# A change to a kernel

A Trainium2 kernel in raw Bass for eight cores. Each change is traced through the code before it is run; then its result is given, and at the end why.

## The inputs

From the reference program:

~~~python
D_MODEL = 2048
BATCH = 8
SEQ = 2048
DEPTH = 2
N_A_LAYERS = DEPTH // 2
N_B_LAYERS = DEPTH - N_A_LAYERS
NH_A = 8
DK_A = D_MODEL // 2 // NH_A
DV_A = D_MODEL // NH_A
QK_A = NH_A * DK_A
V_A = NH_A * DV_A
CONV_A = 4
CHUNK = 64
A_IN_COLS = 2 * QK_A + 3 * V_A + 2 * NH_A
NH_B = 16
DH_B = 128
W_B = NH_B * DH_B
QBLOCK = 128
ALPHA = (2.0 * DEPTH) ** 0.25
BETA = (8.0 * DEPTH) ** -0.25
LN_EPS = 1e-5
kernel_name = "yoco_mlstm_stickbreaking_hybrid"
def setup_inputs(seed: int = 0) -> dict:
    key = jax.random.key(seed)
    ks = jax.random.split(key, 16)
    f32 = jnp.float32
    nrm = lambda k, shape: jax.random.normal(k, shape, f32)
    x = nrm(ks[0], (BATCH, SEQ, D_MODEL))
    a_w_in = nrm(ks[1], (N_A_LAYERS, D_MODEL, A_IN_COLS)) * D_MODEL ** -0.5
    i_bias = 0.1 * nrm(ks[2], (N_A_LAYERS, NH_A))
    f_bias = jnp.linspace(3.0, 6.0, NH_A, dtype=f32)[None, :] + 0.1 * nrm(ks[3], (N_A_LAYERS, NH_A))
    a_gate_b = jnp.concatenate([i_bias, f_bias], axis=-1)
    a_conv_w = nrm(ks[4], (N_A_LAYERS, CONV_A, 2 * QK_A)) * CONV_A ** -0.5
    a_conv_b = 0.01 * nrm(ks[5], (N_A_LAYERS, 2 * QK_A))
    a_head_g = 1.0 + 0.02 * nrm(ks[6], (N_A_LAYERS, V_A))
    a_w_out = nrm(ks[7], (N_A_LAYERS, V_A, D_MODEL)) * (V_A ** -0.5) * BETA
    a_ln_g = 1.0 + 0.02 * nrm(ks[8], (N_A_LAYERS, D_MODEL))
    a_ln_b = 0.02 * nrm(ks[9], (N_A_LAYERS, D_MODEL))
    kv_w = nrm(ks[10], (D_MODEL, 2 * W_B)) * D_MODEL ** -0.5
    b_w_in = nrm(ks[11], (N_B_LAYERS, D_MODEL, 2 * W_B)) * D_MODEL ** -0.5
    b_w_out = nrm(ks[12], (N_B_LAYERS, W_B, D_MODEL)) * (W_B ** -0.5) * BETA
    b_ln_g = 1.0 + 0.02 * nrm(ks[13], (N_B_LAYERS, D_MODEL))
    b_ln_b = 0.02 * nrm(ks[14], (N_B_LAYERS, D_MODEL))
    return {"x": x, "a_w_in": a_w_in, "a_gate_b": a_gate_b, "a_conv_w": a_conv_w, "a_conv_b": a_conv_b,
            "a_head_g": a_head_g, "a_w_out": a_w_out, "a_ln_g": a_ln_g, "a_ln_b": a_ln_b,
            "kv_w": kv_w, "b_w_in": b_w_in, "b_w_out": b_w_out, "b_ln_g": b_ln_g, "b_ln_b": b_ln_b}
~~~

## The kernel

This version passes the check below. Parts that the changes do not touch are left out, as marked.

~~~python
import contextlib
import math
import numpy as np
import concourse.bass as bass
import concourse.mybir as mybir
from concourse.bass_utils import run_bass_kernel_spmd
F32 = mybir.dt.float32
BF16 = mybir.dt.bfloat16
AF = mybir.ActivationFunctionType
ALU = mybir.AluOpType
AX = mybir.AxisListType
S = 2048
D = 2048
KC = 16
NT = 16
# ... lines 16 to 18 left out
ALPHA = (2.0 * 2) ** 0.25
# ... lines 20 to 22 left out
K = 1024
SCALE = 128.0 ** -0.5
STRETCH = [(0, (0,)), (1, (1, 0)), (2, (2, 1)), (2, (0,)), (3, (3, 2)), (3, (1, 0))]
# ... lines 26 to 29 left out
def lane(n):
    g, i = divmod(n, 4)
    h, s = divmod(g, 6)
    gq, sbs = STRETCH[s]
    diag = sbs[0] == gq
    last = (i + 1) * 128 if diag else 512
    parts = [(b, 512 * p, last if p == len(sbs) - 1 else 512) for p, b in enumerate(sbs[::-1])]
    return h, s, gq, i, diag, parts, parts[-1][1] + parts[-1][2]
FZ0 = [0]
for _n in range(NST):
    FZ0.append(FZ0[-1] + len(lane(_n)[5]))
def avs(g):
    return 10 * (g // 6) + AVN[g % 6] if g >= 0 else 0
class Plan:
    def __init__(self):
        self.ev = []
        self.qk = []
        self.qkord = {}
        self.qkbank = []
# ... lines 49 to 54 stand in the diff
        self.yst = {"A": {}, "B": {}}
        self.uses = {}
        self.gbank, self.vbank, self.slot, self.slotof = [], [], {}, {}
        self.busy, self.ring, self.slots = {}, 0, 19
        self.build()
    def e(self, *a):
        self.ev.append(a)
    def nth(self, slot):
        self.uses[slot] = self.uses.get(slot, 0) + 1
        return 16 * self.uses[slot]
    def bank(self):
        self.ring += 1
        return (self.ring - 1) % 7
    def qk_block(self, h, w, tb, first=False):
        j = len(self.qk)
        self.qk.append((h, w, tb))
        self.qkord[h, w, tb] = j
        self.qkbank.append(self.bank() if first else 3)
        for c in range(0, KC, 4):
            self.e("qk", j, c, c + 4)
            if c + 4 < KC:
                yield None
        self.e("qkx", j)
        self.pend.append(j)
        if tb == 3 and 2 <= h < NH_A - 2:
            self.pieces[:0] = [("ldqk", h + 2, w, p) for p in range(2)]
        yield None
    def flush_silu(self):
        while self.pend:
            j = self.pend.pop(0)
            self.sil.append(j)
# ... lines 86 to 90 left out
    def g_tile(self, m, first=False):
        self.gbank.append(self.bank() if first else (1, 7)[m % 2])
        for c in range(0, KC, 4):
            self.e("g", m, c, c + 4)
            if c + 4 < KC:
                yield None
        self.slot[m] = x = min(y for y in range(self.slots) if y not in self.busy)
        self.busy[x] = m
        self.slotof.setdefault(x, []).append(m)
        self.e("gx", m)
        yield None
    def v_tile(self, m, first=False):
        self.vbank.append(self.bank() if first else 2)
        for c in range(0, KC, 8):
            self.e("v", m, c, c + 8)
            if c + 8 < KC:
                yield None
        self.e("vx", m)
        yield None
    def gv_stream(self):
        for m in range(NT, NN):
            if m % NT == 0:
                self.e("hgs", m // NT)
            yield from self.g_tile(m)
            yield from self.v_tile(m)
            if m % NT == 0 and m // NT + 1 < NH_A:
                self.e("ldhg", m // NT + 1)
            if m % NT == NT - 1:
                if m // NT + 2 < NH_A:
                    self.pieces += [("ldg", m // NT + 2, p) for p in range(12)]
                if m // NT == 6:
                    self.pieces += [("ldwoa", 2, -1, p) for p in range(8)]
    def free_slots(self, low):
        return max((self.slotof[x][-1] for x in self.slotof if x >= low), default=-1) if not any(x >= low for x in self.busy) else None
    def qk_stream(self):
        for h in range(2, NH_A):
            for tb in range(4):
                for w in range(2):
                    yield from self.qk_block(h, w, tb)
        self.pieces += [("ldwoa", 3, -1, p) for p in range(8)]
    def drip(self):
        if self.pieces:
# ... lines 133 to 173 stand in the diff
        if q % 4 == 3:
# ... lines 175 to 181 stand in the diff
            self.yst[X][t, hf] = (q, f"{X}y{i}{hf}{q}", self.nth(f"{X}y{i}{hf}{q}"))
        self.e("fin", X, t, hf)
        if X == "A" and hf == 1:
            self.xtp.append(t)
    def ldx(self, X, t):
        o = self.out[X]
        if t >= NT or t <= o["loaded"] or t > o["maxx"]:
            return
        o["loaded"] = t
        for hf in range(2):
            xq = o["xq"] if X == "A" else o["q"]
            slot = f"{X}x{t % 3}{hf}{xq}"
            self.xld[X][t, hf] = (xq, slot, self.nth(slot))
        self.e("ldx", X, t)
    def ld_mid(self, t):
        if t < NT and t > self.midl:
            self.midl = t
            self.e("ldmid", t)
    def try_load(self):
        p = self.gst["loaded"] + 1
        if p < 8 and p // 2 <= self.gst["done"] and p - 3 <= self.gst["used"]:
            self.gst["loaded"] = p
            self.e("midg", p)
            self.try_load()
    def pull(self, X, n):
        for _ in range(n):
# ... lines 208 to 213 left out
    def proj_stream(self):
        late = None
        for h in range(NH_B):
            order = [(k, tb) for k in range(2) for tb in range(4)] + [(k, tb) for tb in range(4) for k in (2, 3)]
            if h == 0:
                order = [(0, 0), (1, 0), (0, 1), (1, 1), (0, 2), (1, 2), (0, 3), (1, 3)] + order[8:]
            elif h == NH_B - 1:
                order = [(0, 0), (1, 0), (0, 1), (1, 1), (2, 0), (3, 0), (2, 1), (3, 1),
                         (0, 2), (1, 2), (0, 3), (1, 3), (2, 2), (3, 2), (2, 3), (3, 3)]
            for x, (k, tb) in enumerate(order):
                j = len(self.pj)
                self.pj.append((h, "KQVZ"[k], tb))
                self.pjbank.append(self.pbank[j % len(self.pbank)])
                for c in range(0, KC, 4):
                    self.e("pj", j, c, c + 4)
                    if c == 0 and late is not None:
# ... lines 230 to 233 left out
                    if c + 4 < KC:
                        yield None
# ... lines 236 to 238 left out
                if k == 3:
                    self.gates.append(4 * h + tb)
# ... lines 241 to 247 left out
                if h == NH_B - 1:
# ... lines 249 to 254 left out
                    if k == 3 and tb == 2:
                        self.ldx("B", 0)
                        self.ldx("B", 1)
                    if k == 3 and tb == 3:
                        self.feeds += [("ldlnb", p) for p in range(4)]
                yield None
    def feed(self):
        if self.feeds:
            self.e(*self.feeds.pop(0))
        elif self.spare:
            self.e(*self.spare.pop(0))
    def bpull(self, n):
        for _ in range(n):
            if next(self.bstream, "end") == "end":
                self.bleft = 0
                return
            self.bleft -= 1
    def build(self):
        e = self.e
        self.out = {X: dict(banks=[1, 2, 3, 7] if X == "A" else [4, 5, 6], ev=None, fin=[], defer=False, loaded=-1,
                            maxx=0 if X == "A" else NT, q="sp", xq="pool") for X in "AB"}
        self.xtp, self.midl, self.pieces = [], -1, []
        self.gst = {"done": -1, "loaded": 1, "used": -1}
        self.live = {X: self.out_stream(X) for X in "AB"}
        self.left = {"A": 15, "B": 0}
# ... lines 280 to 282 left out
        for tb in range(4):
# ... lines 284 to 287 left out
            else:
# ... lines 289 to 291 left out
                for x, (h, w) in enumerate(heads):
                    for _ in self.qk_block(h, w, tb, True):
                        pass
                    if x:
                        was = self.pend.pop(0)
                        self.sil.append(was)
                        e("silu", was)
# ... lines 299 to 331 left out
        for n in range(NN + 1):
# ... lines 333 to 342 left out
            else:
                assert not self.pieces
                self.opfill("A", 1)
# ... lines 346 to 353 left out
            else:
                self.opfill("A", 4 if n < NN else 3)
# ... lines 356 to 368 left out
            if n >= NN - 2 and n < NN:
                self.opfill("A", 1)
            if n % 4 == 3 and (n + 5) // 4 < 32:
                e("ktr", (n + 5) // 4)
            for nb in list(woa):
                low, start = woa[nb]
                if n >= start and self.free_slots(low) is not None:
                    self.pieces += [("ldwoa", nb, self.free_slots(low), p) for p in range(8)]
                    self.slots = low
                    del woa[nb]
            if n == 120:
                self.ld_mid(0)
                self.ldx("A", 0)
            if n == 125:
                e("ldln", "A")
        e("oc", NN - 1)
        assert not woa and given == 672
        self.bleft, self.bstream, self.gates, self.feeds, self.spare = 64 * NH_B, self.proj_stream(), [], [], []
        self.pbank = [4, 5, 1, 2, 3, 6]
        self.out["A"]["banks"] = [1, 2, 3, 7, 6, 4, 5]
        self.out["A"]["maxx"] = NT
        for u in range(4):
            for p in range(4):
                e("ldwr", u, p)
                self.pull("A", 15)
        self.pull("A", 100000)
        e("xt", self.xtp.pop(0))
# ... lines 396 to 400 left out
    def cross(self):
        e = self.e
        oB = self.out["B"]
        oB["defer"], oB["q"] = True, "pool"
        cost = lambda n: 0.0031 * lane(n)[6] + 0.45
        mm = lambda cols: cols / 2400 + 0.0025
        head = sum(cost(n) for n in range(24))
        own = sum(2 * mm(w) for n in range(24) for _, _, w in lane(n)[5])
        rate = (64 * 4 * mm(512) + own) / head
        t_dve, t_pe, goal = 0.0, 0.0, 0.0
        due, mixes, stores = [], [], []
        def fill(upto):
            nonlocal t_pe
            while t_pe < upto:
                if self.bleft:
                    self.bpull(1)
                elif self.left["B"]:
                    self.opfill("B", 1)
                    self.feed()
                else:
                    break
                t_pe += 4 * mm(512)
            t_pe = max(t_pe, upto)
        def av(g, p):
            nonlocal t_pe
            e("av", g, p)
            parts = lane(4 * g + 3)[5]
# ... lines 428 to 434 stand in the diff
        def store(z):
            e("store", z)
            if z >= 60:
                self.gst["done"] = z - 60
                self.try_load()
                self.left["B"] += 64
        def fz(n):
            nonlocal t_pe
            e("fz", n)
            t_pe += sum(mm(w) for _, _, w in lane(n)[5])
        now, gated = 0, {}
        def settle():
            nonlocal stores, mixes
            for z in stores:
                store(z)
            stores = []
            while mixes and now >= mixes[0][1] and now > gated.get(mixes[0][0], now):
                mix(mixes.pop(0)[0])
        fz(0)
        for n in range(NST):
            now = n
            h, s, gq, i, diag, parts, w = lane(n)
            if n:
                e("car", n - 1)
# ... lines 459 to 465 stand in the diff
                z = self.gates.pop(0)
                gated[z] = n
                e("gate", z, n - 1)
            e("sn", n)
# ... lines 470 to 476 stand in the diff
                due += [(n // 4, p, t_dve) for p in range(len(parts))]
            fill(goal)
        e("sb", NST - 1)
        while due or mixes or stores:
            now += 1
            settle()
            self.opfill("B", 8)
            if due:
                av(*due.pop(0)[:2])
        oB["banks"] = [4, 5, 0, 1, 2, 6]
        oB["defer"], oB["q"] = False, "sp"
        self.pull("B", 100000)
SEMS = """
cst pools constants are written
iv vectors constants are written
u ACT copies of q/k blocks, three each and two in the last token block
qk PE has a q/k block in its bank
# ... lines 494 to 499 left out
g PE has an o/z tile in its bank
ge ACT has the tanh and silu of an o/z tile
gt DVE has an o/z tile's product
vp PE has a v tile in its bank
ve ACT has a v tile in VX
# ... lines 505 to 516 left out
pj PE has a cross projection block in its bank
# ... lines 518 to 531 left out
{_x}om PE has an output block in its bank
{_x}ev DVE steps of output blocks, two each
# ... lines 534 to 536 left out
{_x}fin DVE steps of half output tiles, two each
# ... lines 538 to 541 left out
        self.eng, self.sem, self.seen = eng, sem, {}
    def wait_ge(self, name, v):
        if v > self.seen.get(name, 0):
            self.seen[name] = v
            self.eng.wait_ge(self.sem(name), v)
def build():
# ... lines 548 to 550 left out
    xT_in = dt_in("xT", [4, 128, KC, 512])
    a_qk = dt_in("a_qk", [16, 128, KC, 128])
    a_qk0 = dt_in("a_qk0", [4, 128, 4, 512])
    a_hg = dt_in("a_hg", [1, D])
    a_g = dt_in("a_g", [NH_A, 128, KC, 512])
    a_v = dt_in("a_v", [NH_A, 128, KC, 256])
    a_gi = dt_in("a_gi", [128, KC, 16])
    a_par = dt_in("a_par", [128, 80])
    a_gate_b = dt_in("a_gate_b", [1, 16])
    a_wo = dt_in("a_wo", [4, 128, KC, 512])
    a_ln_g = dt_in("a_ln_g", [1, D])
    a_ln_b = dt_in("a_ln_b", [1, D])
    b_wp = dt_in("b_wp", [64, 128, KC, 128])
    b_wo = dt_in("b_wo", [4, 128, KC, 512])
# ... lines 565 to 567 left out
    mid_a = nc.dram_tensor("mid_a", [NT, 128, KC, 128], BF16).ap()
    mid_b = nc.dram_tensor("mid_b", [8, 128, KC, 256], BF16).ap()
    plan = Plan()
    with contextlib.ExitStack() as es:
        M = es.enter_context(nc.sbuf_tensor("M", [128, 207 * 512], BF16))
        PS = [es.enter_context(nc.psum_tensor(f"PS{i}", [128, 512], F32)) for i in range(8)]
        sems = {}
        def sem(name):
            if name not in sems:
                sems[name] = es.enter_context(nc.semaphore("s_" + name))
            return sems[name]
# ... lines 579 to 581 left out
        def mv(lo, cols, dt=BF16):
            nb = cols * (2 if dt == BF16 else 4)
            ap = M[:, lo // 2:(lo + nb) // 2]
# ... lines 585 to 593 left out
        def w16(lo, cols):
            return mv(lo, KC * cols).rearrange("p (c n) -> p c n", c=KC)
# ... lines 596 to 599 left out
        MV = [al(2, F32) for i in range(2)]
# ... lines 601 to 606 left out
        XTv = mv(0, 4 * KC * 512).rearrange("p (b c j) -> p b c j", b=4, c=KC)
# ... lines 608 to 633 left out
        WGI = al(KC * 16).rearrange("p (c n) -> p c n", c=KC)
# ... lines 635 to 665 left out
        A = [mv((105 + 2 * i) * K, 1024) for i in range(4)] + [al(1024)]
# ... lines 667 to 672 left out
        MID0 = mv(0, 2 * KC * 256).rearrange("p (b c n) -> p b c n", b=2, c=KC)
        SCR = {"A": [[mv(lo, D // 2, F32) for lo in los] for los in
                     ((176 * K, 180 * K), (160 * K, 164 * K), (184 * K + 512, 188 * K + 512))],
               "B": [[mv(lo * K, D // 2, F32) for lo in los] for los in ((32, 36), (40, 44), (64, 79))]}
        LNG = {"A": mv(88 * K, D, F32), "B": mv(48 * K, D, F32)}
        LNB = {"A": mv(96 * K, D, F32), "B": mv(56 * K, D, F32)}
# ... lines 679 to 685 left out
        pjord = {p: j for j, p in enumerate(plan.pj)}
# ... lines 687 to 692 left out
        silord = {j: x for x, j in enumerate(plan.sil)}
# ... lines 694 to 696 left out
        def tensor():
            pe, P_ = Engine(nc.tensor, sem), nc.tensor
            held = {}
            def take(bank, kind, x):
                was, y = held.get(bank, (None, 0))
                held[bank] = (kind, x)
                if was == "qk":
                    pe.wait_ge("u", ucum[y + 1])
                elif was == "ca":
                    pe.wait_ge("ca", y)
                elif was == "g":
                    pe.wait_ge("ge", y + 1)
                elif was == "v":
                    pe.wait_ge("ve", y + 1)
                elif was == "sc":
                    pe.wait_ge("stm", y + 1)
                elif was == "num":
                    pe.wait_ge("oa", 6 * y + 5)
# ... lines 715 to 721 stand in the diff
                    else:
                        pe.wait_ge("pk", kqvs[y])
                elif was == "fz":
                    pe.wait_ge("us", y + 1)
                elif was == "mix":
                    pe.wait_ge("mx", y + 1)
            def xt_in(tb, c):
                pe.wait_ge(f"d_xt{c // 4 % 2}" if tb == 0 else f"d_xt{c // 8}", 16 * (c // 8 + 1) if tb == 0 else 32 + 16 * tb)
            def qk(j, lo, hi):
                h, w, tb = plan.qk[j]
                s = (2 * h + w) % 4
                bank = plan.qkbank[j]
                if lo == 0:
                    take(bank, "qk", j)
                    if h >= 2:
                        pe.wait_ge(f"d_wqk{s}", 32 * (h // 2))
                for c in range(lo, hi):
# ... lines 739 to 741 left out
                    mm = P_.matmul(PS[bank][:, :], lhsT=WQK[s][:, c, :], rhs=XTv[:, tb, c, :],
                                   start=(c == 0), stop=(c == KC - 1))
                if hi == KC:
                    mm.then_inc(sem("qk"), 1)
            def gif(tb):
                pe.wait_ge("d_wgi", 16)
                for t in range(4 * tb, 4 * tb + 4):
                    for c in range(KC):
                        xt_in(tb, c)
                        mm = P_.matmul(PS[7][:, t * 16:(t + 1) * 16],
                                       lhsT=XTv[:, tb, c, (t % 4) * 128:(t % 4 + 1) * 128],
                                       rhs=WGI[:, c, :], start=(c == 0), stop=(c == KC - 1))
# ... lines 754 to 771 left out
            def g(m, lo, hi):
                h, t = m // NT, m % NT
                bank = plan.gbank[m]
                if lo == 0:
                    take(bank, "g", m)
                    if h:
                        pe.wait_ge(f"d_wag{h % 2}", 128 * ((h + 1) // 2))
                for c in range(lo, hi):
                    if h == 0:
                        pe.wait_ge(f"d_g0{c // 4 % 2}", 16 * (c // 8 + 1))
                    mm = P_.matmul(PS[bank][:, :], lhsT=XTv[:, t // 4, c, (t % 4) * 128:(t % 4 + 1) * 128],
                                   rhs=WAG[h % 2][:, c, :], start=(c == 0), stop=(c == KC - 1))
                if hi == KC:
                    mm.then_inc(sem("g"), 1)
            def v(m, lo, hi):
                h, t = m // NT, m % NT
                bank = plan.vbank[m]
                if lo == 0:
                    take(bank, "v", m)
                    if h:
                        pe.wait_ge(f"d_wav{h % 2}", 64 * ((h + 1) // 2))
                for c in range(lo, hi):
                    if h == 0:
                        pe.wait_ge(f"d_v0{c // 8}", 16)
                    mm = P_.matmul(PS[bank][:, 0:256], lhsT=XTv[:, t // 4, c, (t % 4) * 128:(t % 4 + 1) * 128],
                                   rhs=WAV[h % 2][:, c, :], start=(c == 0), stop=(c == KC - 1))
                if hi == KC:
# ... lines 799 to 804 left out
                P_.matmul(PS[0][:, 0:128], lhsT=KT[:, b, sl], rhs=QT[:, b, sl], start=True, stop=True).then_inc(sem("sc"), 1)
            def st(n):
                h, t, b, sl, col = blk(n)
                nb = 4 + n % 2
                take(nb, "num", n)
                pe.wait_ge("stm", n + 1)
                pe.wait_ge("ve", n + 1)
                pe.wait_ge("iv", 2)
                mm = P_.matmul(PS[nb][:, 0:257], lhsT=STM[n % 2], rhs=VX[plan.slot[n]], start=True, stop=(t == 0))
                if t > 0:
                    pe.wait_ge("cb", sts(n - 1))
                    mm = P_.matmul(PS[nb][:, 0:257], lhsT=QT[:, b, sl], rhs=CB, start=False, stop=True)
                mm.then_inc(sem("num"), 1)
                if t < NT - 1:
                    take(6, "st", n)
                    pe.wait_ge("kp", n + 1)
# ... lines 821 to 827 stand in the diff
                        pe.wait_ge(f"d_midl{t % 2}", 16 * (t // 2 + 1))
                        pe.wait_ge(f"d_woa{nb}", 128)
                    else:
                        pe.wait_ge(f"d_midg{t // 2 % 3}", 16 * (t // 6 + 1) + (64 if t // 2 % 3 < 2 else 0))
                        pe.wait_ge("mx", 61)
                for c in range(lo, hi):
                    if X == "A":
# ... lines 835 to 841 stand in the diff
                        lhsT = MIDG[t // 2 % 3][:, c, (t % 2) * 128:(t % 2 + 1) * 128]
                        rhs = WOB[4 * nb + c // 4][:, c % 4, :]
                    mm = P_.matmul(PS[bank][:, :], lhsT=lhsT, rhs=rhs, start=(c == 0), stop=(c == KC - 1))
                if hi == KC:
                    mm.then_inc(sem(X + "om"), 1)
            def pj(j, lo, hi):
                h, kind, tb = plan.pj[j]
                u = 4 * h + "KQVZ".index(kind)
                bank = plan.pjbank[j]
                if lo == 0:
                    take(bank, "pj", j)
                    pe.wait_ge(f"d_wr{u % 4}", 64 * (u // 4 + 1))
                    for p in range(2):
                        pe.wait_ge(f"d_x1t{p}", 16 * (2 * tb + 2))
                for c in range(lo, hi):
                    mm = P_.matmul(PS[bank][:, :], lhsT=WR[u % 4][:, c, :], rhs=XTv[:, tb, c, :],
                                   start=(c == 0), stop=(c == KC - 1))
                if hi == KC:
                    mm.then_inc(sem("pj"), 1)
            def fz(n):
                h, _, gq, i, diag, parts, w = lane(n)
                pe.wait_ge("pk", kqvs[pjord[h, "Q", gq]])
                for p, (b, lo, wp) in enumerate(parts):
# ... lines 865 to 867 left out
                    P_.matmul(PS[f % 3][:, 0:wp], lhsT=QTb[gq][h % 2][:, i * 128:(i + 1) * 128],
                              rhs=KTb[b][h % 2][:, 0:wp], start=True, stop=True).then_inc(sem("zf"), 1)
            def av(g, p):
                h, s, gq, _, diag, parts, _ = lane(4 * g + 3)
                z, b = 4 * h + gq, parts[p][0]
                bank = (3, 7)[z % 2]
                first, own = p == 0 and s != 3 and s != 5, diag and p == len(parts) - 1
                if first:
                    take(bank, "mix", z)
# ... lines 877 to 879 left out
                for j in range(4):
                    f0 = j * 128 if own else 0
                    mm = P_.matmul(PS[bank][:, f0:512], lhsT=VVb[b][h % 2][:, j, :], rhs=AT[:, ATJ[s] + 4 * p + j, f0:512],
# ... lines 883 to 885 left out
            own = dict(qk=qk, gif=gif, gate2=gate2, gate3=gate3, gate4=gate4, gate5=gate5, g=g, v=v, sc=sc,
                       st=st, om=om, pj=pj, fz=fz, av=av)
            for name, *a in plan.ev:
                if name in own:
                    own[name](*a)
        def scalar():
            ac, A_ = Engine(nc.scalar, sem), nc.scalar
            def qkx(j):
                h, w, tb = plan.qk[j]
                bank, u, hl = plan.qkbank[j], j % 2, (2 * h + w) % 4
# ... lines 896 to 903 left out
                A_.copy(out=UB[u][:, 3:515], in_=PS[bank][:, :]).then_inc(sem("u"), 1)
                if tb < 3:
                    ac.wait_ge("u", ucum[j] + 1)
                    A_.copy(out=HALO[:, hl, :], in_=PS[bank][:, 509:512]).then_inc(sem("u"), 1)
# ... lines 908 to 932 left out
            def vx(m):
# ... lines 934 to 937 left out
                elif y >= 0:
                    ac.wait_ge("num", y + 1)
                A_.copy(out=VX[x][:, 0:256], in_=PS[plan.vbank[m]][:, 0:256]).then_inc(sem("ve"), 1)
# ... lines 941 to 960 left out
            def norm(X, t):
                p = t % 2
                if X == "B" and t == NT - 1:
                    return
                ac.wait_ge(X + "nrs", 2 * t + 2)
                for hf in range(2):
                    seg = SCR[X][t % 3][hf]
                    A_.activation(out=seg, in_=seg, func=AF.Identity, bias=LS[p][:, 3:4],
                                  scale=LS[p][:, 1:2]).then_inc(sem(X + "xn"), 1)
            def fin(X, t, hf):
                if X == "A":
# ... lines 972 to 975 left out
                    A_.copy(out=XB[t % 2][:, hf * 1024:(hf + 1) * 1024], in_=SCR[X][t % 3][hf]).then_inc(sem("Axb"), 1)
            def px(j):
                h, kind, tb = plan.pj[j]
                bank = plan.pjbank[j]
# ... lines 980 to 982 left out
                if kind == "Z":
                    z = 4 * h + tb
                    ac.wait_ge("mx", z - NSZ + 1)
                    A_.activation(out=SZ[z % NSZ], in_=PS[bank][:, :], func=AF.Sigmoid)
                    ac.wait_ge("sz", z)
                    A_.copy(out=ZC, in_=PS[bank][:, :]).then_inc(sem("sg"), 1)
                elif kind == "V":
# ... lines 990 to 992 left out
                    A_.copy(out=VT[tb % 2], in_=PS[bank][:, :]).then_inc(sem("pk"), 1)
                elif kind == "K":
                    ac.wait_ge("zf", 40 * (h - 1))
                    A_.copy(out=KTb[tb][h % 2], in_=PS[bank][:, :]).then_inc(sem("pk"), 1)
                else:
                    ac.wait_ge("zf", 40 * (h - 1) + (4, 12, 24, 0)[tb])
                    A_.copy(out=QTb[tb][h % 2], in_=PS[bank][:, :]).then_inc(sem("pk"), 1)
            def fz(n):
                parts, w = lane(n)[5:]
                for p, (b, lo, wp) in enumerate(parts):
# ... lines 1003 to 1007 left out
            def car(n):
                s, gq, i = lane(n)[1:4]
                w = lane(n)[6]
                if s in (2, 4):
                    ac.wait_ge("sn", n + 1)
                    A_.copy(out=CAR[gq - 2][:, i:i + 1], in_=P[n % 2][:, 1024 - w:1025 - w]).then_inc(sem("car"), 1)
            def crossinit():
                ac.wait_ge("ci", 3)
            own = dict(qkx=qkx, silu=silu, gate1=gate1, gate5=gate5, gx=gx, vx=vx, kp=kp, st=st, ob=ob, norm=norm,
                       fin=fin, px=px, fz=fz, car=car, crossinit=crossinit)
            for name, *a in plan.ev:
                if name in own:
                    own[name](*a)
        def vector():
# ... lines 1022 to 1032 left out
            def qkx(j):
# ... lines 1034 to 1040 left out
                V.tensor_scalar(out=ACC[u], in0=UB[u][:, 3:515], scalar1=wk(3), scalar2=PRT[:, 64 + ch:65 + ch],
                                op0=ALU.mult, op1=ALU.add).then_inc(sem("acc"), 1)
                for x, k in enumerate((2, 1, 0)):
                    ve.wait_ge("acc", 4 * j + 1 + x)
                    V.scalar_tensor_tensor(out=ACC[u], in0=UB[u][:, k:k + 512], scalar=wk(k), in1=ACC[u],
                                           op0=ALU.mult, op1=ALU.add).then_inc(sem("acc"), 1)
# ... lines 1047 to 1062 left out
            def gate4():
# ... lines 1064 to 1066 left out
                V.tensor_scalar(out=hv(SD0)[:, :, 2:17], in0=th(PS[7][0:1, 128:256])[:, :, 0:15],
                                scalar1=-1.0, scalar2=None, op0=ALU.mult).then_inc(sem("cv"), 1)
# ... lines 1069 to 1075 left out
                V.tensor_tensor(out=ROW[:, 3, :], in0=ROW[:, 3, :], in1=ROW[:, 2, :], op=ALU.subtract).then_inc(sem("cv"), 1)
            def gate5():
                ve.wait_ge("cp", 6)
                ve.wait_ge("ca", 2)
                V.tensor_tensor(out=TMP, in0=AA, in1=PS[7][:, 0:128], op=ALU.subtract).then_inc(sem("cv"), 1)
                V.tensor_tensor(out=BP, in0=BP, in1=PS[7][:, 0:128], op=ALU.subtract).then_inc(sem("cv"), 1)
                ve.wait_ge("ca", 4)
                V.tensor_scalar(out=FL, in0=FL, scalar1=1e18, scalar2=None, op0=ALU.min).then_inc(sem("cv"), 1)
            def gx(m):
                p, x = m % 2, plan.slot[m]
                ve.wait_ge("ge", m + 1)
                V.scalar_tensor_tensor(out=GT[x], in0=GT[x], scalar=1.0, in1=GZ[p],
                                       op0=ALU.add, op1=ALU.mult).then_inc(sem("gt"), 1)
            def sc(n):
# ... lines 1090 to 1093 left out
                V.scalar_tensor_tensor(out=STM[n % 2], in0=PS[0][:, 0:128], scalar=WW[:, col:col + 1],
                                       in1=MASKC, op0=ALU.mult, op1=ALU.mult).then_inc(sem("stm"), 1)
            def st(n):
# ... lines 1097 to 1103 left out
                else:
                    ve.wait_ge("ca", 5)
                    ve.wait_ge("c32", sts(n) - 1)
                    V.scalar_tensor_tensor(out=C32, in0=C32, scalar=DB[:, col:col + 1], in1=PS[6][:, 0:257],
                                           op0=ALU.mult, op1=ALU.add).then_inc(sem("c32"), 1)
            def oa(n):
                h, t, b, sl, col = blk(n)
                p, nb = n % 2, 4 + n % 2
                ss = lambda i: SS[p][:, i:i + 1]
                ve.wait_ge("num", n + 1)
                V.bn_stats(out=BST[p], in_=PS[nb][:, 0:256]).then_inc(sem("oa"), 1)
                ve.wait_ge("cv", 14)
                V.tensor_scalar(out=ss(4), in0=PS[nb][:, 256:257], scalar1=-1.0, scalar2=FL[:, col:col + 1],
                                op0=ALU.mult, op1=ALU.max).then_inc(sem("oa"), 1)
                ve.wait_ge("oa", 6 * n + 2)
                V.tensor_scalar(out=ss(0), in0=PS[nb][:, 256:257], scalar1=ss(4), scalar2=RT_EPS,
                                op0=ALU.max, op1=ALU.mult).then_inc(sem("oa"), 1)
                V.bn_aggr(out=BMV[p], in_=BST[p]).then_inc(sem("oa"), 1)
                ve.wait_ge("oa", 6 * n + 4)
                ve.wait_ge("mk", n - 1)
                ve.wait_ge("gm", n + 1)
                V.scalar_tensor_tensor(out=HB[p], in0=PS[nb][:, 0:256], scalar=BMV[p][:, 0:1], in1=GT[plan.slot[n]],
                                       op0=ALU.subtract, op1=ALU.mult).then_inc(sem("oa"), 1)
# ... lines 1127 to 1145 stand in the diff
                V.tensor_scalar(out=ls(2), in0=MV[p][:, 0:1], scalar1=-1.0, scalar2=None, op0=ALU.mult)
                V.tensor_scalar(out=ls(0), in0=MV[p][:, 1:2], scalar1=LN_EPS, scalar2=None, op0=ALU.add).then_inc(sem(X + "nm"), 1)
            def fin(X, t, hf):
                f = 2 * t + hf
# ... lines 1150 to 1160 stand in the diff
                                               op0=ALU.mult, op1=ALU.add).then_inc(sem("Bfin"), 1)
                    return
                ve.wait_ge(X + "xn", f + 1)
                ve.wait_ge(f"d_{X}ln", 32 if X == "A" else 64)
                V.tensor_tensor(out=seg, in0=seg, in1=LNG[X][:, hs], op=ALU.mult).then_inc(sem(X + "fin"), 1)
                ve.wait_ge(X + "fin", 2 * f + 1)
                V.tensor_tensor(out=seg, in0=seg, in1=LNB[X][:, hs], op=ALU.add).then_inc(sem(X + "fin"), 1)
            def crossinit():
                for q in range(NT):
                    for hf in range(2):
                        _, slot, v = plan.yst["A"][q, hf]
                        ve.wait_ge("d_" + slot, v)
                for p in range(2):
                    ve.wait_ge(f"d_x1t{p}", 128)
                ve.wait_ge("Axb", 32)
                V.memset(ZZ, 0.0)
# ... lines 1177 to 1183 left out
            def cars(n):
                h, s = divmod(n // 4, 6)
                return 8 * h + (0, 0, n % 4 + 1, 4, n % 4 + 5, 8)[s]
            def sn(n):
                h, s, gq, i, diag, parts, w = lane(n)
# ... lines 1189 to 1191 left out
                else:
                    ve.wait_ge("car", cars(n - 4))
                    init, d1 = CAR[gq - 2][:, i:i + 1], ZZ[:, 0:1].broadcast_to([128, w + 1])
# ... lines 1195 to 1198 left out
                V.tensor_tensor_scan(out=rev(P[n % 2], 1024 - w, 1025), data0=rev(U[n % 2], 1024 - w, 1025), data1=d1,
                                     initial=init, op0=ALU.mult, op1=ALU.max).then_inc(sem("sn"), 1)
            def sb(n):
# ... lines 1202 to 1204 left out
                V.tensor_tensor(out=A[n % NA][:, 0:w], in0=P[n % 2][:, 1025 - w:1025], in1=P[n % 2][:, 1024 - w:1024],
                                op=ALU.subtract).then_inc(sem("sb"), 1)
            def mix(z):
                h, gq = divmod(z, 4)
                ve.wait_ge("av", avs(6 * h + (0, 1, 3, 5)[gq]))
                ve.wait_ge("sz", z + 1)
                if h == NH_B - 1 and gq == 0:
# ... lines 1212 to 1217 left out
                V.tensor_tensor(out=dst, in0=two(PS[(3, 7)[z % 2]][:, :]), in1=two(SZ[z % NSZ][:, :]), op=ALU.mult).then_inc(sem("mx"), 1)
            own = dict(qkx=qkx, gate1=gate1, gate2=gate2, gate3=gate3, gate4=gate4, gate5=gate5, gx=gx, sc=sc, st=st,
                       oa=oa, ev=ev, norm=norm, fin=fin, crossinit=crossinit, sn=sn, sb=sb, mix=mix)
            for name, *a in plan.ev:
                if name in own:
                    own[name](*a)
        def load_x(q, X, t):
            for hf in range(2):
                _, slot, v = plan.xld[X][t, hf]
                if t >= 3:
                    _, yslot, yv = plan.yst[X][t - 3, hf]
                    q.wait_ge("d_" + yslot, yv)
                    if X == "A":
                        q.wait_ge("Axb", 2 * (t - 3) + hf + 1)
                if X == "B":
                    q.wait_ge("pj", pjord[NH_B - 1, "Z", 2] + 1)
                    if t == 2:
                        q.wait_ge("zf", 40 * (NH_B - 1))
                        q.wait_ge("av", 10 * (NH_B - 1))
                        for tb in range(4):
                            q.wait_ge(f"d_vt{tb}", 256)
                    _, yslot, yv = plan.yst["A"][t, hf]
                    q.wait_ge("d_" + yslot, yv)
                elif t == 0:
                    q.wait_ge("silu", 64)
                elif t <= 2:
                    q.wait_ge("num", NN)
                    q.wait_ge("oa", 6 * NN)
                    q.wait_ge("mk", NN)
                    q.wait_ge("gt", NN)
                    q.wait_ge("st", sts(NN - 1))
                q.eng.dma_start(out=SCR[X][t % 3][hf], in_=(x_in if X == "A" else y_out)[t * 128:(t + 1) * 128, hf * 1024:(hf + 1) * 1024]).then_inc(sem("d_" + slot), 16)
        def store_y(q, X, t, hf):
# ... lines 1251 to 1257 stand in the diff
            q.wait_ge(X + "fin", 2 * (2 * t + hf) + 2)
            if X == "B":
                _, xslot, xv = plan.xld["B"][t, hf]
                q.wait_ge("d_" + xslot, xv)
            q.eng.dma_start(out=y_out[t * 128:(t + 1) * 128, hf * 1024:(hf + 1) * 1024], in_=SCR[X][t % 3][hf]).then_inc(sem("d_" + slot), 16)
        def gpsimd():
            po, G = Engine(nc.gpsimd, sem), nc.gpsimd
            G.memset(ONE32, 1.0).then_inc(sem("cst"), 1)
            po.wait_ge("cst", 1)
            G.affine_select(out=ID32, in_=ONE32, pattern=[[1, 128]], compare_op=ALU.is_equal, fill=0.0, base=0,
                            channel_multiplier=-1).then_inc(sem("cst"), 1)
            G.affine_select(out=MASKC, in_=ONE32, pattern=[[1, 128]], compare_op=ALU.is_ge, fill=0.0, base=0,
                            channel_multiplier=-1).then_inc(sem("cst"), 1)
            def ldqk(h, w, p):
                s, c = (2 * h + w) % 4, slice(8 * p, 8 * p + 8)
                po.wait_ge("qk", plan.qkord[h - 2, w, 3] + 1)
# ... lines 1274 to 1287 left out
            WQ0 = mv(112 * K, 4 * KC * 128).rearrange("p (s n) -> p s n", s=4)
# ... lines 1289 to 1315 left out
            def hgs(h):
                po.wait_ge(f"d_hg{h % 2}", 16 * (h // 2 + 1))
                G.tensor_scalar(out=HGR[h % 2], in0=HGR[h % 2], scalar1=0.5, scalar2=None, op0=ALU.mult).then_inc(sem("hg"), 1)
            def gx(m):
# ... lines 1320 to 1322 left out
                G.tensor_tensor(out=GT[x], in0=GT[x], in1=HGR[h % 2], op=ALU.mult).then_inc(sem("gm"), 1)
# ... lines 1324 to 1328 left out
            def ldwoa(nb, n, p):
                if nb == 0:
# ... lines 1331 to 1333 left out
                if nb < 2:
# ... lines 1335 to 1337 left out
                elif nb == 3:
                    po.wait_ge("qk", 64)
                elif nb == 2:
                    po.wait_ge("g", 112)
                c = slice(2 * p, 2 * p + 2)
                G.dma_start(out=WOA[nb][:, c, :], in_=a_wo[nb][:, c, :]).then_inc(sem(f"d_woa{nb}"), 16)
            def norm(X, t):
# ... lines 1345 to 1348 left out
                G.tensor_tensor(out=LS[p][:, 3:4], in0=LS[p][:, 2:3], in1=LS[p][:, 1:2], op=ALU.mult).then_inc(sem(X + "nrs"), 1)
# ... lines 1350 to 1363 left out
            def gate(z, after):
                po.wait_ge("sg", z + 1)
                po.wait_ge("sb", after)
                G.tensor_tensor(out=SZ[z % NSZ], in0=SZ[z % NSZ], in1=ZC, op=ALU.mult).then_inc(sem("sz"), 1)
            def ldwob(i, p):
                nb, q = i // 4, i % 4
                if i < 11:
                    po.wait_ge("ci", 3)
                    po.wait_ge("Aom", 64)
                    G.dma_start(out=WOB[i][:, p, :], in_=b_wo[nb][:, q * 4 + p, :]).then_inc(sem("d_wob0"), 16)
                else:
                    po.wait_ge("pj", pjord[(NH_B - 1, "Z", 1) if i == 15 else (NH_B - 1, "KQVZ"[i - 11], 3)] + 1)
                    G.dma_start(out=WOB[i][:, p, :], in_=b_wo[nb][:, q * 4 + p, :]).then_inc(sem(f"d_wob{nb}"), 16)
            def stored(g, hs):
                for h in hs:
                    z = 4 * h + g
                    po.wait_ge(f"d_ms{z % 3}", 16 * (ms_before(z) + 1))
            def ldlnb(p):
                po.wait_ge("pj", len(plan.pj))
                hs = slice(1024 * (p % 2), 1024 * (p % 2) + 1024)
                G.dma_start(out=(LNG, LNB)[p // 2]["B"][:, hs], in_=(b_ln_g, b_ln_b)[p // 2][:, hs].partition_broadcast(128)).then_inc(sem("d_Bln"), 16)
# ... lines 1385 to 1403 left out
            def ldx(X, t):
                if plan.xld[X][t, 0][0] == "pool":
                    load_x(po, X, t)
            def fin(X, t, hf):
                if plan.yst[X][t, hf][0] == "pool":
                    store_y(po, X, t, hf)
            own = dict(hgs=hgs, gx=gx, oa=oa, ldg=ldg, ldqk=ldqk, ldwoa=ldwoa, norm=norm, ldwr=ldwr, gate=gate, ldwob=ldwob, preload=preload, ldlnb=ldlnb,
                       midg=midg, ldx=ldx, ldmid=ldmid, fin=fin)
            for name, *a in plan.ev:
                if name in own:
                    own[name](*a)
        def sync():
# ... lines 1416 to 1436 left out
            def ldx(X, t):
                if plan.xld[X][t, 0][0] == "sp":
                    load_x(sp, X, t)
            def ldln(X):
                sp.wait_ge("g", NN)
                Q.dma_start(out=LNG[X], in_=a_ln_g.partition_broadcast(128)).then_inc(sem(f"d_{X}ln"), 16)
                Q.dma_start(out=LNB[X], in_=a_ln_b.partition_broadcast(128)).then_inc(sem(f"d_{X}ln"), 16)
            def fin(X, t, hf):
                if plan.yst[X][t, hf][0] == "sp":
# ... lines 1446 to 1457 left out
            def sb(n):
# ... lines 1459 to 1461 left out
                Q.dma_start_transpose(out=AT[:, ATJ[s]:ATJ[s] + w // 128, i * 128:(i + 1) * 128], in_=A[n % NA][:, 0:w]).then_inc(sem(f"d_tr{n % NA}"), 16)
            def store(z):
                h, gq = divmod(z, 4)
                if h == NH_B - 1 and gq == 0:
                    return
                sp.wait_ge("mx", z + 1)
                Q.dma_start(out=mid_b[2 * gq:2 * gq + 2, :, h, :].rearrange("b p n -> p b n"),
                            in_=MS[z % 3].rearrange("p (b n) -> p b n", b=2)).then_inc(sem(f"d_ms{z % 3}"), 16)
            own = dict(ldhg=ldhg, ktr=ktr, mt=mt, oc=oc, ldx=ldx, ldln=ldln, fin=fin, xt=xt, vt=vt, sb=sb, store=store)
            for name, *a in plan.ev:
                if name in own:
                    own[name](*a)
            for X in "AB":
                for t in range(NT):
                    for hf in range(2):
                        _, slot, v = plan.yst[X][t, hf]
# ... lines 1478 to 1489 left out
def _tiles(w, n):
    k, cols = w.shape
    return np.ascontiguousarray(w.reshape(KC, 128, cols // n, n).transpose(2, 1, 0, 3))
def kernel(**inputs):
# ... lines 1494 to 1524 left out
    for i in range(8):
        xt = np.ascontiguousarray(x[i].reshape(4, 512, KC, 128).transpose(0, 3, 2, 1))
        maps.append(dict(w, x=np.ascontiguousarray(x[i]), xT=xt))
    res = run_bass_kernel_spmd(nc, maps, core_ids=list(range(8)))
    return np.stack([r["y"] for r in res.results], axis=0)
~~~

## The check

Each version is built for the chip and then run in the instruction-level simulator with its race detector on. The run must end, and the outputs must be finite and agree with the reference within bounds. A version can fail by a data race, a semaphore race, a deadlock, NaN or inf, wrong values, a read of memory that it has not written, or a refusal by the build. The simulator fills memory that was never written with NaN and refuses most reads of bytes that still belong to an earlier tile. The race detector takes semaphore waits and drains, with what follows from them, as order. Queue order serves between TensorE's matmuls and transposes, except in the row-tile case below; on another engine it does not order a compute instruction's write after an earlier compute instruction's read, whatever the distance. It also counts as data races, when nothing orders them, two engines on one PSUM bank and 32-partition quadrant, reads included; two matmuls from different row tiles of one tiling mode into one bank and quadrant; and two Pool instructions in which different Q7 cores both read or both write the same 16 partitions, the cores being counted from each operand's start partition. A wait on an engine's compute instruction covers its earlier compute instructions. Most reads of SBUF or PSUM bytes last written under another tensor's name are refused, padding included.

## Change 1, to the kernel above

~~~diff
--- before.py
+++ after.py
@@ -49,6 +49,7 @@
         self.sil = []
         self.pend = []
         self.ombank = {"A": [], "B": []}
+        self.ompos = {"A": {}, "B": {}}
         self.pj = []
         self.pjbank = []
         self.xld = {"A": {}, "B": {}}
@@ -133,41 +134,41 @@
             self.e(*self.pieces.pop(0))
     def out_stream(self, X):
         o = self.out[X]
-        for t in range(NT):
-            self.ldx(X, t)
-            self.e("needmid", X, t)
-            if X == "A":
-                self.ld_mid(t)
-                self.ld_mid(t + 1)
-            elif t % 2 == 0:
-                self.gst["used"] = t // 2 - 1
-                self.try_load()
-            if X == "B" or t == 0:
+        order = [divmod(q, 4) for q in range(4 * NT)]
+        if X == "B":
+            order[:8] = [(0, 0), (0, 1), (0, 2), (1, 0), (1, 1), (1, 2), (0, 3), (1, 3)]
+        for pos, (t, nb) in enumerate(order):
+            if nb == 0:
+                self.ldx(X, t)
+                if X == "A":
+                    self.ld_mid(t)
+                    self.ld_mid(t + 1)
+                elif t % 2 == 0:
+                    self.gst["used"] = t // 2 - 1
+                    self.try_load()
+                if X == "B" or t == 0:
+                    self.ldx(X, t + 1)
+            self.ompos[X][4 * t + nb] = pos
+            self.ombank[X].append(o["banks"][pos % len(o["banks"])])
+            for c in range(0, KC, 4):
+                self.e("om", X, 4 * t + nb, c, c + 4)
+                if c + 4 < KC:
+                    yield None
+            was, o["ev"] = o["ev"], 4 * t + nb
+            if was is not None:
+                self.evict(X, was)
+            if not o["defer"]:
+                self.evict(X, 4 * t + nb)
+                o["ev"] = None
+            if o["fin"] and (nb in ((0, 1) if X == "B" and t == NT - 1 else (1, 2)) or len(o["fin"]) > 2):
+                self.finish(X, *o["fin"].pop(0))
+            if X == "A" and nb == 0:
                 self.ldx(X, t + 1)
-            for nb in range(4):
-                q = 4 * t + nb
-                self.ombank[X].append(o["banks"][q % len(o["banks"])])
-                for c in range(0, KC, 4):
-                    self.e("om", X, q, c, c + 4)
-                    if c + 4 < KC:
-                        yield None
-                was, o["ev"] = o["ev"], q
-                if was is not None:
-                    self.evict(X, was)
-                if not o["defer"]:
-                    self.evict(X, q)
-                    o["ev"] = None
-                if nb in ((0, 1) if X == "B" and t == NT - 1 else (1, 2)) and o["fin"]:
+            if nb == 2 and (X == "B" or t == 0):
+                self.ldx(X, t + 2)
+            if pos == 4 * NT - 1:
+                while o["fin"]:
                     self.finish(X, *o["fin"].pop(0))
-                if X == "A" and nb == 0:
-                    self.ldx(X, t + 1)
-                if nb == 2 and (X == "B" or t == 0):
-                    self.ldx(X, t + 2)
-                if nb < 3:
-                    yield None
-            if t == NT - 1:
-                for f in o["fin"]:
-                    self.finish(X, *f)
             yield None
     def evict(self, X, q):
         self.e("ev", X, q)
@@ -175,7 +176,7 @@
             if X == "A" and self.xtp:
                 self.e("xt", self.xtp.pop(0))
             self.e("norm", X, q // 4)
-            self.out[X]["fin"] = [(q // 4, 0), (q // 4, 1)]
+            self.out[X]["fin"] += [(q // 4, 0), (q // 4, 1)]
     def finish(self, X, t, hf):
         i, q = t % 3, self.out[X]["q"]
         for _ in range(2 if X == "B" and t == NT - 1 else 1):
@@ -428,7 +429,7 @@
             h, s, gq = lane(4 * g)[:3]
             t_pe += sum(mm(w) for w in ((128, 256, 384, 512) if parts[p][0] == gq else (512,) * 4))
             if p == len(parts) - 1 and AVN[s] in (1, 3, 6, 10):
-                mixes.append((4 * h + gq, now + 2))
+                mixes.append((4 * h + gq, now + (2 if self.bleft else 1)))
         def mix(z):
             e("mix", z)
             stores.append(z)
@@ -459,7 +460,7 @@
             if n + 1 < NST:
                 fz(n + 1)
             settle()
-            goal += cost(n) * (rate if self.bleft else 3.2)
+            goal += cost(n) * (rate if self.bleft else 3.9)
             first = t_pe
             fill(first + (goal - first) / 2)
             if self.gates and w >= 512:
@@ -470,7 +471,7 @@
             if n:
                 e("sb", n - 1)
             for _ in range(2):
-                if due and t_dve - due[0][2] > 9.0:
+                if due and t_dve - due[0][2] > (9.0 if self.bleft else 4.0):
                     av(*due.pop(0)[:2])
             t_dve += cost(n)
             if i == 3:
@@ -715,7 +716,7 @@
                 elif was == "st":
                     pe.wait_ge("c32", sts(y))
                 elif was in ("omA", "omB"):
-                    pe.wait_ge(was[2] + "ev", 2 * y + 1)
+                    pe.wait_ge(was[2] + "ev", 2 * plan.ompos[was[2]][y] + 1)
                 elif was == "pj":
                     if plan.pj[y][1] == "Z":
                         pe.wait_ge("sg", zs_[y])
@@ -821,7 +822,7 @@
                     P_.matmul(PS[6][:, 0:257], lhsT=KP[n % 2], rhs=VX[plan.slot[n]], start=True, stop=True).then_inc(sem("st"), 1)
             def om(X, q, lo, hi):
                 t, nb = q // 4, q % 4
-                bank = plan.ombank[X][q]
+                bank = plan.ombank[X][plan.ompos[X][q]]
                 if lo == 0:
                     take(bank, "om" + X, q)
                     if X == "A":
@@ -835,7 +836,7 @@
                         lhsT, rhs = MIDL[t % 2][:, c, :], WOA[nb][:, c, :]
                     else:
                         pe.wait_ge("d_wob0", 704)
-                        if nb == 2 and c >= 8:
+                        if nb == 2 and c >= 12:
                             pe.wait_ge("d_wob2", 64)
                         if nb == 3:
                             pe.wait_ge("d_wob3", 256)
@@ -1127,19 +1128,19 @@
                 V.scalar_tensor_tensor(out=ss(1), in0=ss(0), scalar=ss(0), in1=BMV[p][:, 1:2],
                                        op0=ALU.mult, op1=ALU.add).then_inc(sem("oa"), 1)
             def ev(X, q):
-                t, nb = q // 4, q % 4
+                t, nb, pos = q // 4, q % 4, plan.ompos[X][q]
                 seg = SCR[X][t % 3][nb // 2][:, (nb % 2) * 512:(nb % 2 + 1) * 512]
-                ve.wait_ge(X + "om", q + 1)
+                ve.wait_ge(X + "om", pos + 1)
                 _, slot, v = plan.xld[X][t, nb // 2]
                 ve.wait_ge("d_" + slot, v)
-                V.scalar_tensor_tensor(out=seg, in0=seg, scalar=ALPHA, in1=PS[plan.ombank[X][q]][:, :],
+                V.scalar_tensor_tensor(out=seg, in0=seg, scalar=ALPHA, in1=PS[plan.ombank[X][pos]][:, :],
                                        op0=ALU.mult, op1=ALU.add).then_inc(sem(X + "ev"), 1)
-                ve.wait_ge(X + "ev", 2 * q + 1)
+                ve.wait_ge(X + "ev", 2 * pos + 1)
                 V.bn_stats(out=STATS[t % 2][:, nb * 6:(nb + 1) * 6], in_=seg).then_inc(sem(X + "ev"), 1)
             def norm(X, t):
                 p = t % 2
                 ls = lambda i: LS[p][:, i:i + 1]
-                ve.wait_ge(X + "ev", 8 * t + 8)
+                ve.wait_ge(X + "ev", 2 * plan.ompos[X][4 * t + 3] + 2)
                 V.bn_aggr(out=MV[p], in_=STATS[p]).then_inc(sem(X + "nm"), 1)
                 ve.wait_ge(X + "nm", 2 * t + 1)
                 ve.wait_ge(X + "xn", 2 * (t - 1))
@@ -1150,11 +1151,13 @@
                 seg = SCR[X][t % 3][hf]
                 hs = slice(hf * 1024, (hf + 1) * 1024)
                 if X == "B" and t == NT - 1:
-                    ve.wait_ge("d_Bln", 64)
-                    V.scalar_tensor_tensor(out=seg, in0=seg, scalar=MV[t % 2][:, 0:1], in1=LNG[X][:, hs],
-                                           op0=ALU.subtract, op1=ALU.mult).then_inc(sem("Bfin"), 1)
-                    ve.wait_ge("Bnrs", 2 * t + 1)
-                    ve.wait_ge("Bfin", 4 * t + 3 * hf + 1)
+                    if hf == 0:
+                        ve.wait_ge("d_Bln", 64)
+                        for k in range(2):
+                            V.scalar_tensor_tensor(out=SCR[X][t % 3][k], in0=SCR[X][t % 3][k], scalar=MV[t % 2][:, 0:1],
+                                                   in1=LNG[X][:, k * 1024:(k + 1) * 1024], op0=ALU.subtract, op1=ALU.mult).then_inc(sem("Bfin"), 1)
+                        ve.wait_ge("Bnrs", 2 * t + 1)
+                    ve.wait_ge("Bfin", 4 * t + hf + 1)
                     for k in range(2):
                         ks, kb = slice(512 * k, 512 * k + 512), slice(hf * 1024 + 512 * k, hf * 1024 + 512 * k + 512)
                         V.scalar_tensor_tensor(out=seg[:, ks], in0=seg[:, ks], scalar=LS[t % 2][:, 1:2], in1=LNB[X][:, kb],
@@ -1251,7 +1254,7 @@
             _, slot, v = plan.yst[X][t, hf]
             if X == "B" and t == NT - 1:
                 for k in range(2):
-                    q.wait_ge("Bfin", 4 * t + 3 * hf + 2 + k)
+                    q.wait_ge("Bfin", 4 * t + 2 * hf + 3 + k)
                     lo = hf * 1024 + 512 * k
                     q.eng.dma_start(out=y_out[t * 128:(t + 1) * 128, lo:lo + 512], in_=SCR[X][t % 3][hf][:, 512 * k:512 * k + 512]).then_inc(sem("d_" + slot), 16)
                 return
~~~

### Trace

1. The diff, in order.
- `ompos` is added: a map from output block q to its position.
- `out_stream` runs over `order`. For B the first eight blocks are q = 0, 1, 2, 4, 5, 6, 3, 7. The `needmid` event goes. `ldx`, `try_load` and `finish` are keyed by (t, nb).
- `evict` appends to `fin` instead of replacing it.
- In `cross`, the mix delay is 2 or 1, the fill rate is 3.9, and the av threshold is 9.0 or 4.0.
- `take`, `om`, `ev` and `norm` use positions for semaphores Aom/Bom and Aev/Bev and for `ombank`.
- The wait on `d_wob2` moves from c >= 8 to c >= 12.
- The last B tile's `fin` and its stores recount `Bfin`.

2. Positions against the semaphores. PE increments `Bom` in issue order, so block q=4 at pos 3 gives 4, and `ev` waits for `pos + 1` = 4. q=3 at pos 6 waits for 7. DVE evicts in the same order, so the first step of q=3 makes `Bev` 13 and the second 14. `norm` of tile 0 waits for 2*6+2 = 14, which covers q=0, 1, 2 and 3. Tile 1 waits for 16. A middle block, q=30, has pos 30 and is unchanged. The last, q=63, waits for 64 and 127. The bank is appended at index pos and read at `ombank[X][ompos]`. These agree. A keeps pos = q throughout.

3. Statistics and the bank hand-over. STATS[0] and STATS[1] now fill alternately for tiles 0 and 1, in separate buffers. Tile 2 writes STATS[0] after `norm(0)`, whose `bn_aggr` is waited for by `ve.wait_ge(X + "nm", 2 * t + 1)`. `take` waits for `2 * pos + 1`, the accumulation that reads the PSUM bank. With three banks, pos 3 takes the bank of pos 0 and waits for Bev 1. Its `ev` is emitted once pos 1 is done, so nothing circular arises there.

4. Yields. The old loop yielded three times between chunks and once after each block, four per block in all. The new loop also gives four, with 64 blocks. The `left` arithmetic stays valid. No `needmid` key is in any printed `own` dictionary, so its removal takes away no handler.

5. Does the order of x loads still fit three slots? SCR holds tile t in slot t % 3, and `load_x` for t >= 3 does
`_, yslot, yv = plan.yst[X][t - 3, hf]` and `q.wait_ge("d_" + yslot, yv)`.
So the load of B tile 3 blocks its queue until the store of B tile 0 has completed. The old stream's t=1 went as follows with `defer` set: block q=4 evicted q=3 and set `fin`; nb=1 finished (0,0); nb=2 finished (0,1); then `ldx(B, 3)` was emitted. The store events thus stood ahead of the load.

6. The new stream by hand, with `loaded` = 1 after `proj_stream` issued `ldx` of 0 and 1, and `maxx` = NT = 16.
- pos 0, (0,0): `ldx` 0 and 1 return at once.
- pos 2, (0,2): nb == 2, so `ldx(B, 2)`; loaded = 2. No earlier tile is waited for in the slot.
- pos 3, (1,0): `ldx` 1 and 2 return at once. `fin` is empty.
- pos 4, (1,1): `fin` is empty.
- pos 5, (1,2): q=5 is evicted, since the eviction lags one block. `fin` is still empty, because `evict` fills it only for q % 4 == 3, and q=3 is not computed yet. Then `if nb == 2 and (X == "B" or t == 0): self.ldx(X, t + 2)` calls `ldx(B, 3)`. Neither `t <= o["loaded"]` (3 <= 2) nor `t > o["maxx"]` stops it. The event ("ldx", "B", 3) is emitted.
- pos 6, (0,3): q=6 evicted.
- pos 7, (1,3): q=3 evicted, `norm(B, 0)` emitted, `fin` = (0,0), (0,1). nb is 3 and the list has two entries, not more than two, so nothing finishes.
- pos 8, (2,0): q=7 evicted, `norm(B, 1)`, and `fin` has four entries, so (0,0) finishes. pos 9 finishes (0,1).

7. Can the load wait without harm? In `cross`, `oB["q"]` is "pool", and for B the load queue is `o["q"]`. The Pool program runs `for name, *a in plan.ev` in order, so `ldx(B, 3)` reaches `po.wait_ge("d_By00pool", 16)` first. Only `store_y` increments that semaphore, and its first use is tile 0's. That store is the later event ("fin", "B", 0, 0) on the same Pool queue. The wait sits in front of its own increment. `Ay` slots have another prefix and cannot supply it.

8. Is an escape possible if the cross phase ends between pos 5 and pos 8, so that the store goes to "sp"? The store waits for `Bfin`. DVE's `fin` waits for `Bxn`, ACT's `norm` waits for `Bnrs`, and `Bnrs` is incremented by Pool's `norm(X, t)`, emitted behind the blocked load. The circle closes there too. If pos 5 already falls after the change to "sp", both the load and the later store are on the sync queue, in the same wrong order. Every placement of the yields therefore hangs, and the left-out `pull` and `opfill` bodies only decide which one applies.

9. The remaining places. `d_wob2`: i = 8, 9, 10 are loaded under `d_wob0`, 11*4*16 = 704. For nb=2, c 8 to 11 reads WOB[10], covered by 704, and c >= 12 reads WOB[11], covered by `d_wob2` 64. The move is sound.

10. Last tile's `Bfin`. Tiles 0 to 14 leave 60. hf=0 adds 61 and 62, waits for 61, then adds 63 and 64. hf=1 waits for 62 and adds 65 and 66. The stores wait for 63, 64, 65, 66. Each value matches its half.

11. The cross timing. A due group is stamped after `t_dve += cost(n)`, so on the next step the difference is 0 and `sb` of the group's last lane is emitted before any `av`. Mix still needs `now > gated`. The threshold changes move the issue only, and `mix` waits for `av` and `sz`.

12. Weighing. Positions, banks, `Bfin` and WOB waits hold. The load of B tile 3 is issued at pos 5, while the normalisation and stores of tile 0 come at pos 7 and later. Its queue waits for a store that stands behind it, on every schedule. The forecast is a hang: Pool stops, then DVE, ACT and PE starve behind it. No race or wrong value was found that would be met before it.

Verdict before the run: it deadlocks (chance of passing: 3 in 100).

### Result

The version deadlocked.

~~~text
DeadlockException: Deadlock detected!
simulate(): machine quiescent with 5 timeline(s) still parked — deadlock:
  Core 0: PL waits for an instruction of its own.
  Core 0: PL is stuck at I-1611 (EventSemaphore, just before kernel.py:1252): s_d_By00pool (Sem216) is 0 and must be >= 16. PL I-1627 (DMACopy, kernel.py:1265) would add 16, but comes 16 instructions after this wait, on the same engine; 3 more instructions would add to it.
  Core 0: DVE is stuck at I-10048 (EventSemaphore, just before kernel.py:1168): s_Bxn (Sem149) is 0 and must be >= 1. ACT I-15537 (Activation, kernel.py:969) would add 1, but comes 1 instruction after I-15536, where ACT is stuck; 29 more instructions would add to it.
  Core 0: SP is stuck at I-3723 (EventSemaphore, just before kernel.py:1465): s_sb (Sem134) is 375 and must be >= 376. DVE I-10067 (TensorTensor, kernel.py:1208) would add 1, but comes 19 instructions after I-10048, where DVE is stuck; 8 more instructions would add to it.
  Core 0: PE is stuck at I-30625 (EventSemaphore, just before kernel.py:845): s_Bev (Sem146) is 16 and must be >= 17. DVE I-10055 (TensorScalarPtr, kernel.py:1136) would add 1, but comes 7 instructions after I-10048, where DVE is stuck; 111 more instructions would add to it.
  Core 0: ACT is stuck at I-15536 (EventSemaphore, just before kernel.py:969): s_Bnrs (Sem148) is 0 and must be >= 2. PL I-1616 (TensorTensor, kernel.py:1350) would add 1, but comes 5 instructions after I-1611, where PL is stuck; 31 more instructions would add to it.
~~~

## Trying a fix

Steps 5 to 8 found this fault. PL at I-1611 waits in `load_x` for s_d_By00pool >= 16, and its own I-1627 is tile 0's store. Besides the load at pos 5, the `ldx(X, t + 1)` at pos 8 and pos 12 and the `ldx(B, 4)` at pos 10 also precede a needed finish, so each B load must follow its store event.

~~~diff
--- before.py
+++ after.py
@@ -147,5 +147,5 @@
                     self.gst["used"] = t // 2 - 1
                     self.try_load()
-                if X == "B" or t == 0:
+                if t == 0:
                     self.ldx(X, t + 1)
             self.ompos[X][4 * t + nb] = pos
@@ -165,5 +165,9 @@
             if X == "A" and nb == 0:
                 self.ldx(X, t + 1)
-            if nb == 2 and (X == "B" or t == 0):
+            if X == "B":
+                nxt = o["loaded"] + 1
+                if (nxt - 3, 1) in self.yst[X] if nxt >= 3 else nb == 2:
+                    self.ldx(X, nxt)
+            elif nb == 2 and t == 0:
                 self.ldx(X, t + 2)
             if pos == 4 * NT - 1:
~~~

Under `defer`, B tile 3 now loads at pos 9, tile 4 at pos 12 and tile 5 at pos 14, each after both store events of the tile three before. Later tiles keep nb == 2, no tile is skipped, and every load precedes its first eviction. Tile 2 stays at pos 2, so its waits are unchanged. The remaining risk is a fault in the altered cross timing or in left-out lines that the hang hid; the positions and counts recount cleanly. Chance of passing: 85 in 100.

The patched version passed the check.

The run confirms that the patched order ends without a hang or race; it was not run on a chip. The patch cures the fault, adds no wait and keeps the reordering. The hunks were not tested apart. The cause says the `ldx(X, t + 1)` at pos 8 and pos 12 "also precede a needed finish"; in the failing version both return at `t <= o["loaded"]`, and would act only once the earlier loads moved.

## Why change 1 failed

Each engine runs its own program in order, so a wait cannot be met by a later instruction of that program; this comes from the code and the message. Before the change, both `finish` events of the tile that last held the slot came ahead of the `ldx`. A chip would hang too (not run): the Trainium skill's DMA page puts the wait on the issuing sequencer, and its page on debugging hangs lists unsatisfiable waits.

The trace in hindsight. Steps 6 and 7 decided it and hold: the order of load, normalisation and first finish, and the load and the store on one Pool program.

Recounted: `Bev` 16 is eight evicted blocks of two steps each, and the `Bfin` values 63 to 66 and the 704 and 64 of the `wob` waits come out as written.

Step 8 argued for a cross phase that ends early, over left-out `pull` and `opfill` bodies. The message settles that the Pool case applies; the others were not run. The patched version keeps the code cleared in steps 2, 3, 9, 10 and 11.

To carry over. When a change reorders blocks across tiles that share a rotating buffer, replay the event list and check that no reload which waits for the old tile's store stands, in its engine's program, ahead of that store or of an instruction on which the store depends, through other engines too.
